# A change to a kernel

A Trainium2 kernel in raw Bass. Each change is traced through the code before it is run; then its result is given, and at the end why.

## The inputs

From the reference program:

~~~python
D_MODEL = 1024
BATCH = 1
SEQ = 256
DEPTH = 2
D_MIX = D_MODEL
HEAD_DIM = 64
RET_HEADS = 4
RET_WIDTH = RET_HEADS * HEAD_DIM
RET_CHUNK = 128
ROPE_BASE = 10000.0
NSA_HEADS = 8
NSA_KV_HEADS = 2
NSA_GROUP = NSA_HEADS // NSA_KV_HEADS
NSA_WIDTH = NSA_HEADS * HEAD_DIM
NSA_KV_WIDTH = NSA_KV_HEADS * HEAD_DIM
CMP_LEN = 32
CMP_STRIDE = 16
SEL_LEN = 64
N_SELECT = 16
WINDOW = 512
NSA_QBLOCK = 64
N_BRANCH = 3
FORCE_SCORE = 1.0e4
LRU_WIDTH = D_MIX - RET_WIDTH - NSA_WIDTH
LRU_BLOCKS = 4
LRU_BLOCK_DIM = LRU_WIDTH // LRU_BLOCKS
CONV_WIDTH = 4
LRU_C = 8.0
DEEPNORM_ALPHA = (2.0 * DEPTH) ** 0.25
DEEPNORM_BETA = (8.0 * DEPTH) ** -0.25
LN_EPS = 1e-5
IN_SIZES = (RET_WIDTH,) * 4 + (NSA_WIDTH,) + (NSA_KV_WIDTH,) * 6 + (NSA_WIDTH, NSA_HEADS * N_BRANCH, LRU_WIDTH, LRU_WIDTH)
D_IN = sum(IN_SIZES)
IN_SPLIT_POINTS = tuple(int(v) for v in np.cumsum(IN_SIZES)[:-1])
N_MIXERS = 2
DSW_GROUPS = ((128, 1), (512, 4), (2048, 16))
DSW_N_GROUPS = len(DSW_GROUPS)
def setup_inputs(seed=0):
    out = dict(first_inputs(seed))
    for name, value in second_inputs(seed + 1).items():
        if name != "x":
            out[name + "_2"] = value
    return out
def setup_inputs(seed=0):
    import zlib
    import numpy as np
    out = dict(_drawn_inputs(seed))
    spreads = {}
    factors = {'nsa_cmp_pos': 4.6,
     'lru_conv_b': 4.727,
     'lru_b_a': 8.0,
     'lru_b_x': 8.0,
     'norm_mix_2': 6.167,
     'norm_ffn_2': 3.516,
     'a_q_gain_2': 8.0,
     'a_k_gain_2': 8.0,
     'b_q_gain_2': 8.0,
     'b_k_gain_2': 8.0}
    for name, (base, spread) in spreads.items():
        noise = np.random.default_rng([zlib.crc32(name.encode()), seed]).standard_normal(out[name].shape)
        drawn = base * np.exp(spread * noise) if base else spread * noise
        out[name] = __import__('jax').numpy.asarray(drawn.astype(out[name].dtype))
    for name, factor in factors.items():
        out[name] = (out[name] * factor).astype(out[name].dtype)
    return out
~~~

## The kernel

This version passes the check below. Parts that the changes do not touch are left out, as marked.

~~~python
import math
from contextlib import ExitStack
import numpy as np
import concourse.bass as bass
from concourse import mybir
S = 256
TT = S // 128
D = 1024
KD = D // 128
HD = 64
LAYERS = 2
D_IN = 3352
# ... lines 13 to 15 left out
PW = 2848
# ... lines 17 to 39 left out
    row = np.arange(128)
# ... lines 41 to 58 left out
def laid_out(inputs):
# ... lines 60 to 66 left out
    a["lru_gates"] = gates.transpose(3, 4, 0, 1, 2, 5)
# ... lines 68 to 81 left out
def build(nc, dram, out):
    F = mybir.dt.float32
# ... lines 84 to 141 left out
        before = sum(d["last"] for d in BLOCKS[:b])
# ... lines 143 to 150 left out
    UNIT0 = [0, 16, 32, 40]
# ... lines 152 to 168 left out
    with ctx:
        def sb(name, shape, dt=F):
            return ctx.enter_context(nc.sbuf_tensor(name, shape, dt))
        def sem(name):
            return ctx.enter_context(nc.semaphore(name))
# ... lines 174 to 221 left out
        def cut(at, n, pattern=None, **sizes):
            v = area[:, at:at + n]
            return v.rearrange(pattern, **sizes) if pattern else v
        proj = cut(0, TT * PW, "p (t n) -> p t n", t=TT)
        R = TT * PW
        rot = cut(R, 1024, "p (t n) -> p t n", t=TT)
        ret_P = cut(R, 1536, "p (h n) -> p h n", h=4)
        rot_b = cut(R + 1536, 1024, "p (t n) -> p t n", t=TT)
        ret_T = cut(R + 1536, 1024, "p (c n) -> p c n", c=4)
        lru_w = cut(R + 2560, 2048, "p (k c n) -> p k c n", k=4, c=2)
        R += 4608
        nT = cut(R, 3072, "p (c n) -> p c n", c=12)
        R += 3072
        blk = cut(R, 1024, "p (v m n) -> p v m n", v=2, m=16)
        R += 1024
        cw = cut(R, 2048, "p (v m n) -> p v m n", v=2, m=16)
        R += 2048
        lru_T = cut(R, 1024, "p (c n) -> p c n", c=4)
# ... lines 240 to 246 stand in the diff
        k_bd = cut(BLK + 512, 32, "p (e n) -> p e n", e=2)
        k_c2 = cut(BLK + 576, 128, "p (c n) -> p c n", c=2)
        v_c = cut(BLK + 704, 64)
        cmp_L = cut(BLK + 768, 256)
        tmp_tok = cut(CW, 1024)
        held = cut(CW + 1024, 512)
        cmp_PT = cut(CW + 1536, 256)
        cmp_pos = cut(LRU_T, 32, "p (v m) -> p v m", v=2)
        RET_P = TT * PW
        ln_v = [cut(LRU_T, 1024), cut(RET_P, 1024)]
        ln_f = cut(RET_P + 1024, 16, "p (v k) -> p v k", v=2)
        ln_fs = cut(RET_P + 1040, 16, "p (v k) -> p v k", v=2)
# ... lines 259 to 262 left out
        qkv = cut(0, 9216, "p (t n) -> p t n", t=TT)
        sq = [cut(at, 1024, "p (t n) -> p t n", t=TT) for at in (9216, 13312, 14336, 15616, 10240, 11264, 3072)]
        stage = cut(10240, 3072, "p (s c n) -> p s c n", s=2, c=6)
        dil_P = cut(10240, 4608, "p (s n) -> p s n", s=4)
        dil_PT = cut(14848, 2304, "p (s n) -> p s n", s=6)
        block_st = cut(14848, 256, "p (s n) -> p s n", s=8)
        block_P = cut(13312, 1536, "p (s n) -> p s n", s=4)
        big_PT = cut(15616, 1536, "p (s n) -> p s n", s=4)
        bias_T = cut(17152, 1536)
        hot = cut(TT * PW + 4608, 384)
        allowed = cut(TT * PW + 4992, 768, "p (k n) -> p k n", k=2)
        vec = cut(TT * PW + 6144, 768, "p (k n) -> p k n", k=2)
        ps = [ctx.enter_context(nc.psum_tensor(f"ps{i}", [128, 512], F)) for i in (0, 1)]
        ps_mid = ctx.enter_context(nc.psum_tensor("ps_mid", [128, 2560], F))
        ps23, ps4, ps5, ps6 = ps_mid[:, 0:1024], ps_mid[:, 1024:1536], ps_mid[:, 1536:2048], ps_mid[:, 2048:2560]
        ps7 = ctx.enter_context(nc.psum_tensor("ps7", [128, 512], F))
        pair_bank = [ps6, ps7]
        nsa_bank = [ps4, ps5, ps23[:, 0:512], ps23[:, 512:1024], ps6, ps7]
        act_bank = [ps4, ps5, ps23[:, 0:512], ps23[:, 512:1024]]
# ... lines 282 to 339 left out
        s_ready = sem("s_ready")
        ttr_done = sem("ttr_done")
# ... lines 342 to 347 left out
        pt_a = sem("pt_a")
# ... lines 349 to 375 left out
        FOLD_BANK = [ps_mid[:, 512 * i:512 * i + 512] for i in range(5)] + [ps7]
        def bias_of(u):
            if u >= DSW_HEADS:
                return bias_T[:, S * (u % 4):S * (u % 4) + S]
            return bias_T[:, 768 * (u % 4):768 * (u % 4) + 768] if u % 4 < 2 else y[:, u % 4 - 2, 0:768]
        def folded(q, i, at):
            c0 = 1536 * (1 - q) + 256 * i + (0, 128, 1024)[at]
            step = (512, 512, 128)[at]
            return [qkv[:, :, c0 + step * j:c0 + step * j + 128] for j in range(2)], spread_columns(c0, step)
        def spread_columns(c0, step):
            v = qkv[:, 0:1, c0:c0 + 1]
# ... lines 387 to 392 stand in the diff
            s = u % 6
            return dil_P[:, s, :] if s < 4 else tables[:, 1152 * (s - 4):1152 * (s - 4) + 1152]
        def dil_scores(e):
            return ps_mid[:, 1280 * e:1280 * e + 768], ps_mid[:, 1280 * e + 768:1280 * e + 1152]
        NEEDS = {"in0": X0, "out0": Y0, "in1": X1, "out1": Y1, "dsw": DSW_U, "dswo": DSW_Y,
                 "up0": FFN0_U, "moba": MOBA_U, "mobao": MOBA_Y, "up1": FFN1_U}
        def bank_of(a, i):
            return act_bank[i]
        def qk_block(b):
            if BLOCKS[b]["name"] == "dsw":
                i = b - FIRST["dsw"]
# ... lines 404 to 406 left out
        def sums(b, half):
            if b == FIRST["dswo"]:
                return (ps4, ps5)[half]
            return ps23[:, 512 * half:512 * half + 512] if b == FIRST["mobao"] + 1 else ps[bank(b, half)]
        def t_bank(ph, u, g):
            return ps[u % 2] if ph == 2 else ps4
        def stage_plan(ph, p):
            return [(ps5[:, S * c:S * c + S], [0], c) for c in range(2)]
# ... lines 415 to 435 left out
        AHEAD_B = [2, 1] + [3, 3] * 4 + [2, 2] * 2 + [1, 1]
# ... lines 437 to 487 left out
        def _(pool):
# ... lines 489 to 491 left out
            def compression_operands(l):
# ... lines 493 to 503 left out
                if l == 0:
# ... lines 505 to 510 left out
                    for e in range(2):
                        for m in range(LAYERS):
                            for i in range(2):
                                pool.dma_start(gate_w[64 * e:64 * e + 64, m, i, :, 64 * e:64 * e + 64], dram["lru_gates"][e, :, m, i]).then_inc(gate_in, 16)
# ... lines 515 to 517 left out
            with nc.allow_non_contiguous_dma(reason="vectors of one element per partition"):
# ... lines 519 to 543 left out
                for u in range(DSW_HEADS + MOBA_HEADS):
                    g = UNIT0[2] + u
# ... lines 546 to 550 left out
                    elif DSW_HEADS <= u < DSW_HEADS + 4:
                        for half in range(2):
                            pool.wait_ge(acc_free[half], free_count(FIRST["moba"]))
                    else:
                        pool.wait_ge(ttr_done, g - 4 + 1)
# ... lines 556 to 564 left out
        def _(pe):
            def operand(b, half, k):
# ... lines 567 to 569 left out
                elif name in ("in1", "dsw") and b == FIRST[name]:
                    pe.wait_ge(at_lo, ACT0[NEEDS[name]] + 2 * half + k // 4 + 1)
                elif name in ("out0", "out1") and b == FIRST[name] and half == 0:
                    pe.wait_ge(at_lo, ACT0[NEEDS[name]] + Y_ORDER.index(k) // 2 + 1)
                elif b == FIRST[name] and half == 0:
                    a = NEEDS[name]
                    pe.wait_ge(at_lo, min(ACT0[a] + LRU_CHUNK[a] + k // 2 + 1, ACT0[a + 1]))
            def token_steps(b, half, ks):
# ... lines 578 to 582 left out
                for k in ks:
                    c = CHUNK0[b] + k // 4
                    first, last = d["first"] and k == order[0], d["last"] and k == order[-1]
                    if first and b == FIRST["mobao"] + 1:
                        pe.wait_ge(ttr_done, UNIT0[3] + MOBA_HEADS)
                    elif first and b == FIRST["dswo"]:
                        pe.wait_ge(ttr_done, UNIT0[2] + 8)
                    elif first and freed(b, half) > 1 and b != FIRST["dswo"] + 1:
# ... lines 591 to 593 left out
                    elif half == 0 and k == [t for t in order if t // 4 == k // 4][0]:
# ... lines 595 to 597 left out
                    elif k % 2 == 0:
# ... lines 599 to 602 left out
                    elif d["name"] == "mobao" and k < 4:
# ... lines 604 to 606 left out
                    elif d["use"] == "deepnorm":
# ... lines 608 to 617 left out
                    elif half == 1 and k % 4 == 3:
# ... lines 619 to 623 left out
            def feature_steps(b, j):
# ... lines 625 to 627 left out
                for f in range(4):
# ... lines 629 to 632 left out
                    for k in range(4 * j, 4 * j + 4):
# ... lines 634 to 643 left out
                        if k == 4 * j + 3:
                            if j == 1 and f % 2 == 1:
                                mm.then_inc(acc_ready, 1)
                            elif j == 0 and f == 3:
# ... lines 648 to 708 left out
            def bias_vectors():
                pe.wait_ge(hot_in, 16)
                pe.wait_ge(relb_in, 16)
                pe.matmul(ps7[0:24, 0:384], relb[:, :], hot[0:32], start=True, stop=True).then_inc(vec_ps, 1)
# ... lines 713 to 732 left out
            def retained_acts(l):
                pe.wait_ge(ret_done, l + 1)
                for q in range(4):
                    k, t = q // 2, q % 2
                    mm = pe.transpose(ps7[:, 128 * q:128 * q + 128], y[:, t, 128 * k:128 * k + 128], ident[:, :])
                mm.then_inc(at_ps, 1)
            def retention_transposes(l):
                pe.wait_ge(rot_done, l + 1)
                pe.wait_ge(lru_th, l + 1)
                for c in range(2):
                    for q in range(4):
                        p, t = q // 2, q % 2
                        mm = pe.transpose((ps7, ps5)[c][:, 128 * q:128 * q + 128],
                                          rot[:, t, 256 * c + 128 * p:256 * c + 128 * p + 128], ident[:, :])
                    mm.then_inc(stg_ps, 1)
            def retention_scores(l, heads):
                pe.wait_ge(stg_a, STG0[l] // 2 + 4)
                pe.wait_ge(stg_d, STG0[l] // 2 + 4)
                for h in heads:
                    p, e = h // 2, 64 * (h % 2)
                    q = ret_T[e:e + 64, p, :]
                    k = ret_T[e:e + 64, 2 + p, :]
                    o = (ps7, ps5)[h % 2]
                    if h >= 2:
                        pe.wait_ge(rs_sb, RET_HEADS * l + h - 1)
                    pe.matmul(o[:, 0:S], k[:, 0:128], q[:, :], start=True, stop=True)
                    pe.matmul(o[:, S:384], k[:, 128:256], q[:, 128:256], start=True, stop=True).then_inc(rs_ps, 1)
            def retention_output(l):
                pe.wait_ge(rs_sb, RET_HEADS * l + RET_HEADS)
                pe.wait_ge(rv_centred, l + 1)
                for h in range(RET_HEADS):
                    v = lambda t: proj[:, t, COL["rv"] + 64 * h:COL["rv"] + 64 * h + 64]
                    o1 = ps7[:, 128 * h + 64:128 * h + 128]
                    pe.matmul(o1, ret_P[:, h, 128:256], v(0), start=True, stop=False)
                    pe.matmul(o1, ret_P[:, h, 256:384], v(1), start=False, stop=True)
                    mm = pe.matmul(ps7[:, 128 * h:128 * h + 64], ret_P[:, h, 0:128], v(0), start=True, stop=True)
                mm.then_inc(ro_ps, 1)
            def nsa_pair_scores(l, p):
                c, br = p // 2, p % 2
# ... lines 772 to 787 stand in the diff
            def nsa_weight_transposes(l, u):
                pe.wait_ge(p_scaled, UNIT0[l] + u + 1)
                if u:
                    nsa_emptied(l, u - 1)
                for i, at in enumerate((S, 0, 128)):
                    mm = pe.transpose(ps4[:, 128 * i:128 * i + 128], nsa_weights(u)[:, at:at + 128], ident[:, :])
                mm.then_inc(t_ready, 1)
            def nsa_output(l, p):
                c, br = p // 2, p % 2
                if p == 0 and l:
                    pe.wait_ge(y_ready, 2 * l)
                if p == 4:
                    pe.wait_ge(held_done, l + 1)
                nsa_emptied(l, 2 * p)
                nsa_emptied(l, 2 * p + 1)
                o = ps6[:, S * (c % 2):S * (c % 2) + S]
# ... lines 804 to 812 stand in the diff
                if p == 0:
                    pe.wait_ge(qk_norm, 8)
                if p in (4, 5):
                    pe.wait_ge(qk_norm, 10 + 2 * (p - 4))
                if p:
                    staged(ph, p - 1)
                for c, (bank, _, _) in enumerate(stage_plan(ph, p)):
                    for t in range(2):
                        mm = pe.transpose(bank[:, 128 * t:128 * t + 128], qkv[:, t, 1024 * c + 128 * p:1024 * c + 128 * p + 128], ident[:, :])
                    mm.then_inc(stg_ps, 1)
            def staged(ph, p):
                s = STG0[ph] + len(stage_plan(ph, p)) * (p + 1)
# ... lines 825 to 839 left out
            def dil_pair_scores(p):
# ... lines 841 to 843 left out
                else:
                    pe.wait_ge(ttr_done, UNIT0[2] + 2 * p)
# ... lines 846 to 859 left out
            def part_emptied(u, g):
                engine, n = emptied_by(2, u, g)
                pe.wait_ge({"a": pt_a, "d": pt_d}[engine], n)
            def dil_transposes(u, g):
                if g:
                    part_emptied(u, g - 1)
                else:
                    pe.wait_ge(p_scaled, UNIT0[2] + u + 1)
                    if u >= 2:
                        part_emptied(u - 2, 2)
                for i, at in enumerate((768 + 128 * g, S * g, S * g + 128)):
                    mm = pe.transpose(t_bank(2, u, g)[:, 128 * i:128 * i + 128], dil_weights(u)[:, at:at + 128], ident[:, :])
                mm.then_inc(t_ready, 1)
            def dil_output(p, g):
                if g == 0 and p:
                    pe.wait_ge(pair_lo, p)
                o = ps7[:, S * (p % 2):S * (p % 2) + S]
# ... lines 877 to 886 left out
            def dilated():
# ... lines 888 to 893 left out
                def ahead(count):
                    for _ in range(count):
                        next(rest)
                ahead(21)
                for i in range(2):
                    for n in range(6):
                        fold(i, n)
                        ahead(1)
                dil_pair_scores(0)
                ahead(8)
# ... lines 904 to 942 left out
            def block_scores(p):
                staged(3, p)
                if p:
                    pe.wait_ge(ttr_done, UNIT0[3] + 2 * p)
                q = [stage[64 * e:64 * e + 64, p % 2, 0, :] for e in range(2)]
                k = [stage[64 * e:64 * e + 64, p % 2, 1, :] for e in range(2)]
                for e in range(2):
                    pe.matmul(ps23[:, 512 * e:512 * e + S], q[e][:, 128:256], k[e][:, :], start=True, stop=True)
                for e in range(2):
                    mm = pe.matmul(ps23[:, 512 * e + S:512 * e + 384], q[e][:, 0:128], k[e][:, 0:128], start=True, stop=True)
                mm.then_inc(s_ready, 2)
            def emptied(u):
                engine, n = emptied_by(3, u, 0)
                pe.wait_ge({"a": pt_a, "d": pt_d}[engine], n)
            def block_transposes(u):
                pe.wait_ge(p_scaled, UNIT0[3] + u + 1)
                if u:
                    emptied(u - 1)
                for i, at in enumerate((S, 0, 128)):
                    mm = pe.transpose(t_bank(3, u, 0)[:, 128 * i:128 * i + 128], block_P[:, u % 4, at:at + 128], ident[:, :])
                mm.then_inc(t_ready, 1)
            def block_output(p):
# ... lines 965 to 970 left out
                pt = [big_PT[:, (2 * p + e) % 4, :] for e in range(2)]
# ... lines 972 to 977 left out
            def block_attention():
# ... lines 979 to 991 left out
                def ahead(count):
                    for _ in range(count):
                        next(rest)
# ... lines 995 to 999 left out
                ahead(1)
                block_scores(0)
                ahead(1)
                stage_pair(3, 1)
                ahead(3)
                block_scores(1)
                ahead(3)
                for u in range(MOBA_HEADS):
                    ahead(BLOCK_A[u])
# ... lines 1009 to 1011 left out
                    ahead(BLOCK_B[u])
# ... lines 1013 to 1029 left out
            def nsa_transposes(l, chunks, before):
# ... lines 1031 to 1034 left out
                for c in chunks:
                    for q in range(4 if c < 4 else 2):
# ... lines 1037 to 1040 left out
                        elif c < 2:
                            src = proj[:, t, COL["nq"] + 128 * (2 * c + i):COL["nq"] + 128 * (2 * c + i) + 128]
                        else:
                            at = COL[("nkc", "nvc")[c - 2]] + 64 * i
                            for e in range(2):
                                mm = pe.matmul(nsa_bank[c][64 * e:64 * e + 64, 128 * q:128 * q + 128], proj[:, t, at:at + 64], ident[:, :], start=True, stop=True)
                            continue
                        mm = pe.transpose(nsa_bank[c][:, 128 * q:128 * q + 128], src, ident[:, :])
                    mm.then_inc(stg_ps, 1)
            def compress(l):
                pe.wait_ge(consts_in, 16 * 7)
                pe.wait_ge(cmp_blk, 2 * l + 2)
                pe.wait_ge(cw_in, 16 * 2 * (l + 1))
                pe.wait_ge(stg_d, STG0[l] // 2 + 3)
                for m in range(16):
                    for v in range(2):
                        mm = pe.matmul(ps7[32 * v:32 * v + 32, 64 * v:64 * v + 64], blk[:, v, m, :], cw[:, v, m, :], start=m == 0, stop=m == 15)
                mm.then_inc(cmp_raw, 1)
            def compressed_operands(l):
                pe.wait_ge(cmp_tok, l + 1)
                pe.transpose(ps7[:, 0:32], k_c2[0:32].rearrange("p c n -> p (c n)"), ident[0:32, 0:32])
                pe.matmul(ps7[:, 64:128], rep[:, :], v_c[0:32], start=True, stop=True).then_inc(cmp_kv, 1)
            def compressed_scores(l):
                pe.wait_ge(cmp_kv_used, l + 1)
                for t in range(TT):
                    for p in range(4):
                        mm = pe.matmul(ps7[:, 128 * t + 32 * p:128 * t + 32 * p + 32],
                                       nT[:, p, 128 * t:128 * t + 128],
                                       k_bd.rearrange("p e n -> p (e n)"), start=True, stop=True)
                mm.then_inc(cmp_s, 1)
            def compressed_transposes(l):
                pe.wait_ge(cmp_weighted, l + 1)
                for t in range(TT):
                    mm = pe.transpose(ps7[:, 128 * t:128 * t + 128], cmp_L[:, 128 * t:128 * t + 128], ident[:, :])
                mm.then_inc(cmp_t, 1)
            def compressed_output(l, i):
                pe.wait_ge(cmp_pt, l + 1)
                for c in (2 * i, 2 * i + 1):
                    for e in range(2):
                        mm = pe.matmul(ps6[64 * e:64 * e + 64, S * (c % 2):S * (c % 2) + S], v_bd[:, 2 * c + e, :],
                                       cmp_PT, start=False, stop=i == 0 and c == 1)
                if i == 0:
                    mm.then_inc(o_ready, 1)
            def lru_gates(l):
# ... lines 1085 to 1090 stand in the diff
                mm.then_inc(lru_z, 1)
            def hybrid(l):
                gemms(f"in{l}", 2)
                f, o = FIRST[f"in{l}"], FIRST[f"out{l}"]
                part(f + 2, 0)
                if l == 0:
                    pe.wait_ge(ident_in, 16)
                nsa_transposes(l, (0, 1), 2)
                part(f + 2, 1)
                nsa_transposes(l, (2, 3, 4), 2)
                def dense():
                    for b in range(f + 3, f + 7):
                        for j in range(2):
                            yield from chunk_steps(b, j)
                    yield from token_steps(o, 0, (0, 1, 6, 7))
                    yield from token_steps(o + 1, 0, (0, 1))
                rest = dense()
                def ahead(count):
                    for _ in range(count):
                        next(rest)
                ahead(4)
                nsa_transposes(l, (5,), 3)
# ... lines 1113 to 1134 stand in the diff
                    pass
                tokens(o, 0, (2, 3))
                tokens(o + 1, 0, (2, 3, 6, 7))
                for i in range(2):
                    tokens(o + i, 0, (4, 5))
                pair(o, lambda: normalized_acts(l, 0), (1, 1), 1, [1])
            def warm_up(count):
                for _ in range(count):
                    pe.matmul(ps7[:, 0:128], still, still, start=True, stop=True)
            still = st.rearrange("p a n -> p (a n)")
            pe.wait_ge(st_zero, 1)
# ... lines 1146 to 1157 left out
        def _(act):
            def split_hi(c):
# ... lines 1160 to 1168 left out
                act.activation(w_hi[:, c % RING, :, 0:n], w_raw[:, c % RAW, :, 0:n], ACT.Copy).then_inc(w_hi_done, 1)
            def hidden_hi(g):
                act.wait_ge(h_done, g + 1)
                k = (2 * (g % 16))
                act.activation(h_hi[:, k:k + 2, :].rearrange("p k n -> p (k n)"), y[:, 1, 512 * (g % 2):512 * (g % 2) + 512], ACT.Copy).then_inc(hh_done, 1)
            def take(b, half):
# ... lines 1175 to 1182 left out
                if d["use"] == "proj":
                    dst = proj if d["name"].startswith("in") else qkv
                    act.activation(dst[:, half, d["c0"]:d["c0"] + n], ps[at][:, 0:n], ACT.Copy,
                                   scale=1.0 if dst is proj else rstd[:, 0, half:half + 1]).then_inc(acc_free[at], 1)
                if d["use"] == "window":
                    act.activation(proj[:, half, d["c0"]:d["c0"] + 256], ps[at][:, 0:256], ACT.Copy)
# ... lines 1189 to 1191 left out
                if d["use"] == "qk":
# ... lines 1193 to 1195 left out
                    elif i == 2:
                        act.wait_ge(x_new, TT * LAYERS)
                    act.activation(qkv[:, half, d["c0"]:d["c0"] + n], ps[at][:, :], ACT.Copy)
                    act.activation(squares[:, half, :], ps[at][:, :], ACT.Square).then_inc(acc_free[at], 1)
                if d["use"] == "lru":
                    act.activation(lru_T[:, 2 * half:2 * half + 2, :].rearrange("p c n -> p (c n)"), ps[at][:, :], ACT.Copy).then_inc(acc_free[at], 1)
# ... lines 1202 to 1207 left out
            def after_half(b, half, also=None):
                if half == 0 and b == 0:
                    take(b, 0)
                elif half == 0 and b == 1:
                    take(b, 0)
                    splits(b, 0)
                elif half == 0:
# ... lines 1215 to 1244 left out
            def gemms(name, count=None, begin=None, also={}):
                for i, b in enumerate(blocks(name)[:count]):
# ... lines 1247 to 1250 left out
                    for half in range(2):
                        after_half(b, half, also.get((i, half)))
            def acts_hi(a, kts, gain=None, chunks=None, free=True):
                if a and free:
                    act.wait_ge(acc_ready, 2 * last_block[USED_BY[a - 1]] + 2)
                for i in range(kts // 2) if chunks is None else chunks:
                    act.wait_ge(at_ps, TRANS0[a] + i + 1)
                    to = operands(a, i)[0]
                    for k in range(2):
                        ins = act.activation(to[:, k, :], act_bank[i][:, S * k:S * k + S], ACT.Copy,
                                             scale=norm_g[:, gain, 2 * i + k:2 * i + k + 1])
                    ins.then_inc(at_hi, 1)
            def first_hi(i):
                act.wait_ge(x_in[i], 16)
                act.activation(operands(X0, i)[0].rearrange("p k n -> p (k n)"), first_acts(i), ACT.Copy).then_inc(at_hi, 1)
# ... lines 1266 to 1268 left out
            def normalized_scaled(l, t):
# ... lines 1270 to 1274 left out
                for i in (2 * t, 2 * t + 1):
                    act.wait_ge(at_ps, TRANS0[a] + i + 1)
                    if i >= 2:
                        act.wait_ge(at_lo, ACT0[a] + i - 1)
                    for k in range(4):
                        kt = 4 * (i % 2) + k
                        ins = act.activation(y[:, i % 2, 128 * k:128 * k + 128], act_bank[i][:, 128 * k:128 * k + 128],
                                             ACT.Identity, bias=gs[:, 1, kt:kt + 1], scale=gs[:, 0, kt:kt + 1])
                    ins.then_inc(scaled_done, 1)
                    act.wait_ge(scaled_done, 4 * l + i + 1)
                    act.activation(act_hi[:, 4 * (i % 2):4 * (i % 2) + 4, 128 * t:128 * t + 128],
# ... lines 1286 to 1292 stand in the diff
                        if c == 0:
                            act.wait_ge(stg_ps, stage_count(ph, p, i))
                            g = gs[0]
                            act.activation(stage[:, p % 2, 2 * g:2 * g + 2 * len(gs):2, :],
                                           bank[:, 0:S * len(gs)].rearrange("p (g n) -> p g n", n=S), ACT.Copy,
                                           scale=qk_gain[:, 1:2]).then_inc(stg_a, 1)
                def softmax(u):
                    gu = UNIT0[ph] + u
                    act.wait_ge(ttr_done, gu + 1)
                    w1, w0 = S, 128
                    dn = den[:, gu % 16, :]
                    p, m = weights(u), ttr[:, u % 4, :]
                    act.activation(p[:, 0:w1], p[:, 0:w1], ACT.Exp, bias=m[:, 1:2], scale=-1.0, accum_out=dn[:, 1:2])
                    act.activation(p[:, w1:w1 + w0], p[:, w1:w1 + w0], ACT.Exp, bias=m[:, 0:1],
                                   scale=-1.0, accum_out=dn[:, 0:1]).then_inc(p_ready, 1)
# ... lines 1308 to 1314 stand in the diff
                    softmax(0)
                if start == "second":
                    staged(1)
                    softmax(1)
                if start == "both":
                    softmax(0)
                    softmax(1)
                if start == "next":
                    staged(1)
                if start == "second pair":
                    softmax(2)
                    softmax(3)
# ... lines 1327 to 1344 left out
            def dil_high(p):
                act.wait_ge(pair_ps, p + 1)
                act.activation(act_hi[:, p, :], ps7[:, S * (p % 2):S * (p % 2) + S], ACT.Copy).then_inc(pair_hi, 1)
            def dilated():
                f = FIRST["dsw"]
                def folds(i, ns=(0, 2, 4)):
                    for n in ns:
                        act.wait_ge(fold_ps, 6 * i + n + 1)
                        act.activation(folded(True, i, n // 2)[1], FOLD_BANK[n].rearrange("p (j t n) -> p j t n", j=2, t=2), ACT.Copy,
                                       scale=qk_gain[:, 0:1]).then_inc(fold_a, 1)
                def softmax(u):
                    gu = UNIT0[2] + u
                    act.wait_ge(ttr_done, gu + 1)
# ... lines 1358 to 1361 left out
                def transposed(u, g):
                    act.wait_ge(t_ready, PCH0[2] + 6 * (u // 2) + 2 * g + u % 2 + 1)
                    act.activation(dil_PT[:, 2 * g + u % 2, :], t_bank(2, u, g)[:, 0:384], ACT.Copy).then_inc(pt_a, 1)
# ... lines 1365 to 1405 left out
            def pair_high(p):
# ... lines 1407 to 1410 left out
                act.activation(hi[:, at, :], pair_bank[p % 2][:, 0:S], ACT.Copy).then_inc(pair_hi, 1)
# ... lines 1412 to 1428 left out
            def nsa_transposed(l, c):
                act.wait_ge(stg_ps, STG0[l] + c + 1)
                at, k = ((0, 2), None, (4, 2), None, (8, 1))[c]
                act.activation(nT[:, at:at + k, :].rearrange("p c n -> p (c n)"), nsa_bank[c][:, 0:S * k], ACT.Copy,
# ... lines 1433 to 1436 left out
            def hybrid(l):
# ... lines 1438 to 1461 left out
                def front6():
                    act.wait_ge(cmp_t, l + 1)
                    act.activation(cmp_PT, ps7[:, 0:256], ACT.Copy).then_inc(cmp_pt, 1)
# ... lines 1465 to 1469 left out
                def hook7():
                    lru_gates(l)
                def front8():
                    act.wait_ge(o_ready, 2 * l + 1)
                    act.activation(held, ps6[:, :], ACT.Copy).then_inc(held_done, 1)
                def hook8():
                    take(b + 3, 0)
                    act.wait_ge(stg_ps, STG0[l] + 7)
                    act.activation(ret_T[:, 0:2, :].rearrange("p c n -> p (c n)"), ps7[:, :], ACT.Copy).then_inc(stg_a, 1)
# ... lines 1479 to 1482 left out
                def hook11():
# ... lines 1484 to 1486 left out
                    act.activation(ret_squares, ps7[:, :], ACT.Square).then_inc(ro_squares, 1)
# ... lines 1488 to 1500 left out
            def mixed_hi(l, i):
                if i == 0:
                    act.wait_ge(at_ps, TRANS0[(Y0, Y1)[l]] + 1)
                    act.activation(ret_parts[0], ps7[:, :], ACT.Copy).then_inc(at_hi, 1)
                else:
                    act.wait_ge(y_ready, 2 * l + i)
                    act.wait_ge(acc_ready, 2 * last_block[f"in{l}"] + 2)
                    act.activation(act_hi[:, 2 * i:2 * i + 2, :].rearrange("p k n -> p (k n)"), nsa_gate(i - 1), ACT.Copy).then_inc(at_hi, 1)
            ret_squares = tmp_tok[:, 512:1024]
            lru_gate_out = y[:, :, 768:1024]
            def lru_gates(l):
                act.wait_ge(lru_z, l + 1)
                for i in range(2):
                    for c in range(2):
                        act.activation(lru_w[:, 1 + i, c, :], (ps7, ps5)[i][:, S * c:S * c + S], ACT.Tanh,
                                       bias=lru_hb[:, l, i, c:c + 1], scale=0.5)
                act.activation(lru_gate_out, lru_T[:, 2:4, :], ACT.Tanh, scale=0.5).then_inc(lru_th, 1)
# ... lines 1518 to 1526 left out
            def lru_operand(l):
                act.wait_ge(lru_y, l + 1)
                act.activation(lru_parts[0], lru_w[:, 1, :, :].rearrange("p c n -> p (c n)"), ACT.Copy).then_inc(at_hi, 1)
# ... lines 1530 to 1540 left out
            def head_hi(k):
                act.wait_ge(first_in[k], 16)
                act.activation(w_hi[:, k // 4, k % 4, :], w_raw[:, k // 4, k % 4, :], ACT.Copy).then_inc(w_hi_done, 1)
# ... lines 1544 to 1572 left out
        def _(dve):
# ... lines 1574 to 1613 left out
            def take(b, half):
# ... lines 1615 to 1643 left out
                elif d["use"] == "qk" and half == 1:
# ... lines 1645 to 1676 left out
            def after_half(b, half, also=None):
# ... lines 1678 to 1680 left out
                elif half == 0:
# ... lines 1682 to 1713 left out
            def gemms(name, count=None, begin=None, also={}):
                for i, b in enumerate(blocks(name)[:count]):
# ... lines 1716 to 1724 left out
                    for half in range(2):
                        after_half(b, half, also.get((i, half)))
                    if b == BIAS_BLOCK:
                        bias_vectors()
            def bias_vectors():
                dve.wait_ge(vec_ps, 1)
                dve.wait_ge(allowed_in, 16)
                dve.tensor_tensor(vec[0:24, 0, :], ps7[0:24, 0:384], allowed[0:24, 0, :], ALU.add)
                dve.tensor_tensor(vec[0:16, 1, :], ps7[0:16, 0:384], allowed[0:16, 1, :], ALU.add).then_inc(vec_sb, 1)
# ... lines 1734 to 1737 left out
            def lru_params():
# ... lines 1739 to 1744 left out
                e, s1, s2, pl = lam_exp[:, :], lam_p[:, 0], lam_p[:, 1], lam_p[:, 2]
                done(dve.tensor_scalar(s2, e, 2.0, None, ALU.add))
                done(dve.reciprocal(s1, s2))
                done(dve.tensor_tensor(s1, s1, e, ALU.mult))
                done(dve.tensor_tensor(s2, s1, s1, ALU.mult))
# ... lines 1750 to 1752 left out
                done(dve.scalar_tensor_tensor(out=pl, in0=pl, scalar=1.0, in1=s1, op0=ALU.add, op1=ALU.mult))
# ... lines 1754 to 1786 left out
            def units(ph, n, hooks={}, start=None):
                weights = nsa_weights if ph < 2 else lambda u: block_P[:, u % 4, :]
                PT = big_PT
# ... lines 1790 to 1795 left out
                                dve.wait_ge(stg_a, STG0[ph] // 2 + p + 1)
                            g = gs[0]
                            dve.tensor_copy(stage[:, p % 2, 2 * g + 1:2 * g + 2 * len(gs):2, :],
                                            bank[:, 0:S * len(gs)].rearrange("p (g n) -> p g n", n=S)).then_inc(stg_d, 1)
                def logits(u):
                    gu = UNIT0[ph] + u
                    dve.wait_ge(s_ready, gu + 1)
                    if u >= 4:
                        dve.wait_ge(t_ready, PCH0[ph] + u - 4 + 1)
                    if ph < 2:
                        m1, m0 = causal[:, :], causal[:, 128:256]
                    else:
# ... lines 1808 to 1814 stand in the diff
                                             op0=ALU.add, op1=ALU.min, accum_out=ttr[:, u % 4, 0:1]).then_inc(ttr_done, 1)
                def scaled(u):
                    gu = UNIT0[ph] + u
                    r, p = rden[:, u % 4, :], weights(u)
                    dve.wait_ge(p_ready, gu + 1)
                    done(dve.reciprocal(r, den[:, gu % 16, :]))
                    dve.tensor_scalar(p[:, 0:S], p[:, 0:S], r[:, 1:2], None, ALU.mult)
                    dve.tensor_scalar(p[:, S:384], p[:, S:384], r[:, 0:1], None, ALU.mult).then_inc(p_scaled, 1)
                def gated_pair(u):
                    gu = UNIT0[ph] + u
                    r = rden[:, u % 4:u % 4 + 2, :]
# ... lines 1826 to 1833 left out
                def transposed(u):
                    if emptied_by(ph, u, 0)[0] == "d":
                        dve.wait_ge(t_ready, PCH0[ph] + u + 1)
                        dve.tensor_copy(PT[:, u % 4, :], t_bank(ph, u, 0)[:, 0:384]).then_inc(pt_d, 1)
# ... lines 1838 to 1884 left out
            def dil_low(p):
                dve.wait_ge(pair_hi, p + 1)
                dve.tensor_tensor(act_lo[:, p, :], ps7[:, S * (p % 2):S * (p % 2) + S], act_hi[:, p, :].bitcast(F), ALU.subtract).then_inc(pair_lo, 1)
            def dilated():
# ... lines 1889 to 1893 left out
                def logits(u):
                    gu = UNIT0[2] + u
# ... lines 1896 to 1904 left out
                    ins.then_inc(ttr_done, 1)
                def scaled(u):
                    gu = UNIT0[2] + u
# ... lines 1908 to 1912 left out
                def transposed(u, g):
                    dve.wait_ge(t_ready, PCH0[2] + 6 * (u // 2) + 2 * g + u % 2 + 1)
                    dve.tensor_copy(dil_PT[:, 2 * g + u % 2, :], t_bank(2, u, g)[:, 0:384]).then_inc(pt_d, 1)
# ... lines 1916 to 1976 left out
            def decay_scores(l, h):
                dve.wait_ge(rs_ps, RET_HEADS * l + h + 1)
                o = (ps7, ps5)[h % 2]
# ... lines 1980 to 1985 left out
            ret_o = ps7.rearrange("p (h d) -> p h d", d=HD)
# ... lines 1987 to 1994 left out
                dve.tensor_tensor(rv, rv, spread(st[:, 1, 0:1], [(4, 2), (1, 4), (0, HD)]), ALU.subtract).then_inc(rv_centred, 1)
            def retention_norm(l):
                dve.wait_ge(ro_squares, l + 1)
                done(dve.tensor_reduce(out=st[:, 5, 0:8], in_=squ, axis=AX, op=ALU.add))
                rsqrt(st[:, 5, 0:8], 4.0 / HD, 4.0e-5, st[:, 6, 0:8])
            def retention_gated(l):
                dve.wait_ge(tanh_done, 3 * l + 1)
                done(gate_silu(l, 0, 256, COL["rg"]))
                done(dve.tensor_tensor(cen, ret_o, spread(st[:, 6, 0:1], [(1, 8), (0, HD)]), ALU.mult))
                dve.tensor_tensor(spread(y[:, 0, 0:1], [(HD, 4), (D, 2), (1, HD)]), cen.rearrange("p (h t) d -> p h t d", t=2),
                                  spread(proj[:, 0, COL["rg"]:COL["rg"] + 1], [(HD, 4), (PW, 2), (1, HD)]), ALU.mult).then_inc(ret_done, 1)
            def nsa_transposed(l, chunks):
                for c in chunks:
                    dve.wait_ge(stg_ps, STG0[l] + c + 1)
                    at, k = (None, (2, 2), None, (6, 2), None, (10, 1))[c]
                    dve.tensor_scalar(nT[:, at:at + k, :].rearrange("p c n -> p (c n)"), nsa_bank[c][:, 0:S * k],
                                      HD ** -0.5 if c == 1 else 1.0, None, ALU.mult).then_inc(stg_d, 1)
            def compression_rows(l):
                for v in range(2):
                    dve.memset(spread(blk[:, v, 0, 15:16], [(32, 16), (16, 2), (1, 1)]), 0.0)
                dve.wait_ge(stg_a, STG0[l] // 2 + 2)
                dve.wait_ge(stg_d, STG0[l] // 2 + 2)
                dve.wait_ge(pos_in, 16 * (l + 1))
                for v in range(2):
                    for e in range(2):
                        r = slice(64 * e, 64 * e + 64)
                        ins = dve.tensor_tensor(
                            spread(blk[r, v, 0, 0:1], [(32, 16), (16, 2), (1, N_CMP)]),
                            spread(nT[r, 4 + 2 * v, e:e + 1], [(2, 16), (S, 2), (16, N_CMP)]),
                            spread(cmp_pos[r, v, 0:1], [(1, 16), (0, 2), (0, N_CMP)]), ALU.add)
                    ins.then_inc(cmp_blk, 1)
            def compressed_rows(l):
                dve.wait_ge(cmp_raw, l + 1)
                dve.tensor_copy(k_c2[0:32], spread(ps7[0:32, 0:1], [(0, 2), (1, HD)]))
                dve.tensor_copy(v_c[0:32], ps7[32:64, 64:128]).then_inc(cmp_tok, 1)
            def compressed_operands(l):
                dve.wait_ge(cmp_kv, l + 1)
                dve.tensor_tensor(k_bd, spread(ps7[:, 0:1], [(16, 2), (1, 16)]),
                                  spread(half_of[:, 0:1], [(1, 2), (0, 16)]), ALU.mult)
                dve.tensor_tensor(v_bd, spread(ps7[:, 64:65], [(0, 8), (1, HD)]),
                                  spread(head_of[:, 0:1], [(1, 8), (0, HD)]), ALU.mult).then_inc(cmp_kv_used, 1)
            def compressed_logits(l):
# ... lines 2037 to 2039 left out
                done(dve.tensor_tensor(lv, ps7[:, 0:256].rearrange("p (t h n) -> p t h n", t=2, h=8),
# ... lines 2041 to 2053 left out
            def hybrid(l):
# ... lines 2055 to 2083 left out
                def hook8():
                    lru_gate(l)
                    dve.wait_ge(stg_ps, STG0[l] + 8)
                    dve.tensor_copy(ret_T[:, 2:4, :].rearrange("p c n -> p (c n)"), ps5[:, :]).then_inc(stg_d, 1)
# ... lines 2088 to 2121 left out
            def mixed_lo(l, i):
                a = (Y0, Y1)[l]
                dve.wait_ge(at_hi, ACT0[a] + Y_TILES.index(i) + 1)
                if i == 0:
                    dve.tensor_tensor(ret_parts[1], ps7[:, :], ret_parts[0].bitcast(F), ALU.subtract).then_inc(at_lo, 1)
# ... lines 2127 to 2263 left out
~~~

## The check

Each version is built for the chip and then run in the instruction-level simulator with its race detector on. The run must end, and the outputs must be finite and agree with the reference within bounds. A version can fail by a data race, a semaphore race, a deadlock, NaN or inf, wrong values, a read of memory that it has not written, or a refusal by the build. The simulator fills memory that was never written with NaN and refuses most reads of bytes that still belong to an earlier tile. The race detector takes semaphore waits and drains, with what follows from them, as order. Queue order serves between TensorE's matmuls and transposes, except in the row-tile case below; on another engine it does not order a compute instruction's write after an earlier compute instruction's read, whatever the distance. It also counts as data races, when nothing orders them, two engines on one PSUM bank and 32-partition quadrant, reads included; two matmuls from different row tiles of one tiling mode into one bank and quadrant; and two Pool instructions in which different Q7 cores both read or both write the same 16 partitions, the cores being counted from each operand's start partition. A wait on an engine's compute instruction covers its earlier compute instructions. Most reads of SBUF or PSUM bytes last written under another tensor's name are refused, padding included.

## Change 1, to the kernel above

~~~diff
--- before.py
+++ after.py
@@ -240,7 +240,7 @@
         R += 1024
         nsa_P = cut(R, 768, "p (s n) -> p s n", s=2)
         R += 768
-        nsa_PT = cut(R, 768, "p (s n) -> p s n", s=2)
+        nsa_PT = [cut(R, 768, "p (s n) -> p s n", s=2), cut(R - 8704 + 1024, 768, "p (s n) -> p s n", s=2)]
         assert R + 768 <= AREA
         BLK, CW, LRU_T = R - 4864, R - 3840, R - 1792
         v_bd = cut(BLK, 512, "p (h n) -> p h n", h=8)
@@ -387,6 +387,13 @@
             return bass.AP(v.tensor, v.offset, [v.ap[0], [step, 2], [4608, 2], [1, 128]])
         def nsa_weights(u):
             return nsa_P[:, u % 4, :] if u % 4 < 2 else y[:, u % 4 - 2, 256:640]
+        def nsa_turned(u):
+            return nsa_PT[u // 2 % 2][:, u % 2, :]
+        def nsa_scores(u):
+            if u < 10:
+                at = 512 * (u % 2) + S * (u // 2 % 2)
+                return ps23[:, at:at + S], ps5[:, 128 * (u % 4):128 * (u % 4) + 128]
+            return ps23[:, 512 * (u % 2):512 * (u % 2) + S], ps23[:, 512 * (u % 2) + S:512 * (u % 2) + 384]
         def nsa_gate(i):
             return proj[:, i, COL["ng"]:COL["ng"] + 512]
         def dil_weights(u):
@@ -772,16 +779,16 @@
                 if p == 0:
                     pe.wait_ge(stg_a, STG0[l] // 2 + 3)
                     pe.wait_ge(stg_d, STG0[l] // 2 + 2)
-                else:
-                    pe.wait_ge(ttr_done, UNIT0[l] + 2 * p)
+                elif p > 1:
+                    pe.wait_ge(ttr_done, UNIT0[l] + 2 * p - (2 if p < 5 else 0))
                 if p == 1:
                     pe.wait_ge(stg_d, STG0[l] // 2 + 3)
                 q = [nT[64 * e:64 * e + 64, c, :] for e in range(2)]
                 k = [nT[64 * e:64 * e + 64, 8 + 2 * br, :] for e in range(2)]
                 for e in range(2):
-                    pe.matmul(ps23[:, 512 * e:512 * e + S], q[e][:, 128:256], k[e][:, :], start=True, stop=True)
+                    pe.matmul(nsa_scores(2 * p + e)[0], q[e][:, 128:256], k[e][:, :], start=True, stop=True)
                 for e in range(2):
-                    mm = pe.matmul(ps23[:, 512 * e + S:512 * e + 384], q[e][:, 0:128], k[e][:, 0:128], start=True, stop=True)
+                    mm = pe.matmul(nsa_scores(2 * p + e)[1], q[e][:, 0:128], k[e][:, 0:128], start=True, stop=True)
                 mm.then_inc(s_ready, 2)
             def nsa_emptied(l, u):
                 pe.wait_ge(pt_a, emptied_by(l, u, 0)[1])
@@ -804,9 +811,9 @@
                 c0 = COL[("nvs", "nvw")[br]]
                 v = lambda t, e: proj[:, t, c0 + 64 * e:c0 + 64 * e + 64]
                 for e in range(2):
-                    pe.matmul(o[64 * e:64 * e + 64, :], v(0, e), nsa_PT[:, e, 0:S], start=p % 4 == 0, stop=False)
+                    pe.matmul(o[64 * e:64 * e + 64, :], v(0, e), nsa_turned(2 * p + e)[:, 0:S], start=p % 4 == 0, stop=False)
                 for e in range(2):
-                    mm = pe.matmul(o[64 * e:64 * e + 64, 128:S], v(1, e), nsa_PT[:, e, S:384], start=False, stop=p == 7)
+                    mm = pe.matmul(o[64 * e:64 * e + 64, 128:S], v(1, e), nsa_turned(2 * p + e)[:, S:384], start=False, stop=p == 7)
                 if p == 7:
                     mm.then_inc(o_ready, 1)
             def stage_pair(ph, p):
@@ -1085,6 +1092,7 @@
                 pe.wait_ge(gate_in, 16 * 8)
                 pe.wait_ge(lru_xc, 2 * l + 2)
                 pe.wait_ge(cmp_pt, l + 1)
+                pe.wait_ge(ttr_done, UNIT0[l] + 10)
                 for i in range(2):
                     for c in range(2):
                         mm = pe.matmul((ps7, ps5)[i][:, S * c:S * c + S], gate_w[:, l, i, c, :], lru_w[:, 0, c, :], start=True, stop=True)
@@ -1113,22 +1121,29 @@
                 nsa_pair_scores(l, 0)
                 ahead(3)
                 nsa_pair_scores(l, 1)
+                nsa_pair_scores(l, 2)
                 ahead(3)
-                small = {6: lambda: compressed_transposes(l), 7: lambda: lru_gates(l), 9: lambda: retention_scores(l, (0, 1)), 10: lambda: retention_scores(l, (2, 3)),
-                         11: lambda: retention_output(l)}
+                small = {7: lambda: lru_gates(l), 9: lambda: (nsa_pair_scores(l, 6), retention_scores(l, (0, 1))), 10: lambda: retention_scores(l, (2, 3))}
+                between = {6: lambda: compressed_transposes(l), 11: lambda: retention_output(l)}
                 late = {0: lambda: compress(l), 1: lambda: compressed_operands(l), 2: lambda: compressed_scores(l),
-                        7: lambda: compressed_output(l, 0), 8: lambda: retention_transposes(l),
-                        10: lambda: compressed_output(l, 1), 14: lambda: retained_acts(l)}
+                        8: lambda: retention_transposes(l), 14: lambda: retained_acts(l)}
+                scores = {3: (3, 4), 7: (5,), 11: (7,)}
                 for u in range(16):
                     ahead(AHEAD_A[u])
                     nsa_weight_transposes(l, u)
                     if u in small:
                         small[u]()
-                    ahead(AHEAD_B[u])
-                    if u % 2:
-                        nsa_output(l, u // 2)
-                        if u // 2 + 2 < 8:
-                            nsa_pair_scores(l, u // 2 + 2)
+                    ahead(1)
+                    if u in between:
+                        between[u]()
+                    ahead(AHEAD_B[u] - 1)
+                    for q in scores.get(u, ()):
+                        nsa_pair_scores(l, q)
+                    if u % 4 == 3:
+                        for q in (u // 2 - 1, u // 2):
+                            nsa_output(l, q)
+                    if u in (7, 11):
+                        compressed_output(l, u // 4 - 1)
                     if u in late:
                         late[u]()
                 for _ in rest:
@@ -1286,7 +1301,7 @@
                                    y[:, i % 2, 0:512].rearrange("p (k n) -> p k n", n=128), ACT.Copy).then_inc(at_hi, 1)
             def units(ph, n, hooks={}, start=None, front={}):
                 weights = nsa_weights if ph < 2 else lambda u: block_P[:, u % 4, :]
-                PT = nsa_PT if ph < 2 else big_PT
+                PT = nsa_turned if ph < 2 else lambda u: big_PT[:, u % 4, :]
                 def staged(p):
                     plan = stage_plan(ph, p)
                     for i, (bank, gs, c) in enumerate(plan):
@@ -1308,7 +1323,7 @@
                 def transposed(u):
                     if emptied_by(ph, u, 0)[0] == "a":
                         act.wait_ge(t_ready, PCH0[ph] + u + 1)
-                        act.activation(PT[:, u % (2 if ph < 2 else 4), :], t_bank(ph, u, 0)[:, 0:384], ACT.Copy).then_inc(pt_a, 1)
+                        act.activation(PT(u), t_bank(ph, u, 0)[:, 0:384], ACT.Copy).then_inc(pt_a, 1)
                 if start == "stage":
                     staged(0)
                 if start == "first":
@@ -1808,7 +1823,7 @@
                         bu = u + DSW_HEADS
                         dve.wait_ge(bias_in[bu % 4], 16 * (bu // 4 + 1))
                         m1, m0 = spread(bias_of(bu)[:, 255:256], [(-1, S)]), spread(bias_of(bu)[:, 127:128], [(-1, 128)])
-                    s1, s0 = [ps23[:, 512 * (u % 2) + a:512 * (u % 2) + b] for a, b in ((0, S), (S, 384))]
+                    s1, s0 = nsa_scores(u) if ph < 2 else [ps23[:, 512 * (u % 2) + a:512 * (u % 2) + b] for a, b in ((0, S), (S, 384))]
                     dve.tensor_tensor_reduce(out=weights(u)[:, 0:S], in0=s1, in1=m1, scale=-1.0, scalar=3.0e38,
                                              op0=ALU.add, op1=ALU.min, accum_out=ttr[:, u % 4, 1:2])
                     dve.tensor_tensor_reduce(out=weights(u)[:, S:384], in0=s0, in1=m0, scale=-1.0, scalar=3.0e38,
~~~

### Trace

1. The hunks, in order.
 - Layout: `nsa_PT` becomes a list, the old 768 columns at `R` plus 768 columns at `R - 8704 + 1024`.
 - Helpers: `nsa_turned(u)` picks the list entry by `u // 2 % 2`. `nsa_scores(u)` puts units below 10 into half-banks of `ps23` and quarters of `ps5`.
 - PE scores: pair 1 loses its `ttr_done` wait, pairs 2 to 4 wait for two fewer, and outputs go through `nsa_scores`.
 - PE output: reads `nsa_turned`.
 - `lru_gates`: gains a `ttr_done` wait at `UNIT0[l] + 10`.
 - `hybrid`: scores are issued earlier, outputs go two pairs at a time, and the small jobs move.
 - ACT: `PT` becomes a function.
 - DVE `logits`: reads `nsa_scores(u)`.

2. Layout by hand. `TT * PW` = 5696, and after `R += 4608` R is 10304. `nT` is 10304..13376 in twelve chunks of 256, `blk` runs to 14400, `cw` to 16448 and `lru_T` to 17472. `nsa_P` runs to 18240, so R = 18240. The old names confirm this: `BLK` = 18240 - 4864 = 13376 and `CW` = 14400. The new buffer starts at 18240 - 8704 + 1024 = 10560 and ends at 11328.
 What owns 10560..11328? It is `nT[:, 1]`, `nT[:, 2]` and `nT[:, 3]`. ACT's `nsa_transposed` writes chunks 0 and 1 (`at, k = (0, 2)`), and DVE writes 2 and 3 (`(2, 2)`). These are the transposed queries. `q = [nT[64 * e:64 * e + 64, c, :] ...]` with `c = p // 2` reads chunk 1 for pairs 2 and 3, chunk 2 for pairs 4 and 5, and chunk 3 for pairs 6 and 7.

3. Are those queries dead when the buffer is first written? Units 2 and 3 are the first with `u // 2 % 2` equal to 1. ACT's `transposed(2)` writes 10560..10944 and `transposed(3)` writes 10944..11328. Pairs 0, 1 and 2 are scored before the loop. `scores = {3: (3, 4), 7: (5,), 11: (7,)}` and the entry at 9 read chunks 1 to 3 afterwards.
 Pair 3 is issued at u = 3, after `nsa_weight_transposes(l, 3)` has called `nsa_emptied(l, 2)`. Chunk 1 (10560..10816) has therefore already been replaced by unit 2's weights. The values are finite but wrong, on every schedule.

4. Is the overlap ordered for pair 4? It reads `q[e][:, 128:256]` of chunk 2, columns 10944..11072, which is where `transposed(3)` writes. PE's own wait here is `ttr_done` at `UNIT0[l] + 6`, i.e. DVE's `logits(5)`, whose shown waits are `s_ready` and `t_ready`. The `pt_a` wait for unit 3 comes only in `nsa_output(l, 1)`, after the scores. The dense steps in between have left-out waits, so an accidental order cannot be excluded. No printed line supplies one, so a second race is likely here.

5. PSUM places. `ps_mid[:, 0:1024]` is two banks of 512 fp32, as the Trainium skill's PSUM page gives 512 fp32 per bank. From `at = 512 * (u % 2) + S * (u // 2 % 2)`:
 - unit 0: columns 0..256, bank 0
 - unit 1: 512..768, bank 1
 - unit 2: 256..512, bank 0
 - unit 3: 768..1024, bank 1
 - unit 4: 0..256, bank 0 again
 The second parts of units 0 to 3 all lie in the single bank `ps5`, 128 columns each. Columns are disjoint, but neighbouring pairs share every bank.

6. Can PE write pair 1 or 2 while DVE reads an earlier pair? Pair 0 ends with `mm.then_inc(s_ready, 2)`, and `logits(0)` may then read bank 0 columns 0..256 and `ps5` columns 0..128. Pair 1 now waits only for `stg_d` at `STG0[l] // 2 + 3`, the third DVE transposed copy. Where that copy sits relative to `logits(0)` is left out, although PE issues its transposes before pair 0.
 Pair 2 does not depend on that placement. It waits for `ttr_done` at `UNIT0[l] + 2`, so units 0 and 1 have been read. Pair 1's `s_ready` lets DVE run `logits(2)`, reading bank 0 columns 256..512 and `ps5` 256..384. Meanwhile pair 2 writes bank 0 columns 0..256 and `ps5` 0..128. `nsa_pair_scores(l, 2)` follows pair 1 immediately on PE, with no wait on `ttr_done` 3 or 4.
 All 128 partitions are read, so the quadrants coincide. The PSUM page says two engines on one bank and quadrant collide even at disjoint columns. The check counts that as a data race. Nothing orders DVE's read of unit 2 against PE's write of unit 4.

7. Middle trips. At u = 3, pair 3 waits for 4 and pair 4 for 6. Pair 3 writes units 6 and 7 while units 4 and 5 may be under read in the same banks, and pair 4 does the same against units 6 and 7. The old wait, `UNIT0[l] + 2 * p`, held PE until the previous pair was fully read. The new one holds it only for the pair before that, which protects columns but not banks. Pairs 5 to 7 keep the full count.

8. Deadlock? Pair 5 at u = 7 needs `ttr_done` 10, i.e. units 8 and 9, scored by pair 4 at u = 3. `logits(9)` needs `t_ready` of unit 5, already issued. `lru_gates` at u = 7 needs the same count. Pair 6 at u = 9 needs 12: pair 5 is out and `logits(11)` needs unit 7. Pair 7 at u = 11 needs 14: pair 6 is out and `logits(13)` needs unit 9. These printed counts contain no cycle.

9. Remaining places. `ps5` in `lru_gates` is freed of units 8 and 9 by the added wait. From unit 10 on, scores stay inside `ps23`, away from `ps5`. `PT(u)` for `ph` 3 gives the same `big_PT` slice as before. The new operands are ordinary SBUF and PSUM slices within one bank per matmul, so the build has no evident objection.

10. Weighing. The `nsa_PT` overlay corrupts queries for certain, but that shows only when outputs are compared. The bank sharing of step 6 is met earlier, at pairs 1 and 2 of the first layer, and lacks any ordering wait. The overlay race of step 4 points the same way. The forecast is a data race reported on the PSUM banks of `ps23` or `ps5`, with wrong values behind it.

Verdict before the run: it fails with a data race (chance of passing: 2 in 100).

### Result

The version failed with a data race.

~~~text
PsumBankConflict: PSUM bank conflict (core 0): PE WRITE(ps_mid) and the earlier PE WRITE(ps_mid) both use PSUM bank 5, partitions 0-31, and nothing orders them: the earlier instruction is PE instruction #213 and engine PE is only synchronized with PE instructions through #184. PSUM collision: two Tensor Engine matmuls from different row tiles (stationary operands at SBUF partitions 0 and 64, tiling mode 64x128) write the same PSUM bank quadrant (partitions 0-127 and 0-127) without ordering. The PE array runs different row tiles of one tiling mode concurrently; on trn2 this is NRT error 1004 (PSUM_COLLISION) at 4 or more fp32 columns per matmul and silently wrong sums at 1-2 columns.
Prior Instruction I-724 :  PE Matmult out=[dt.float32@ps_mid_set+1536:[[2560, 128], [1, 128]]] in=[dt.float32@area_set+12352:[[19008, 64], [1, 128]], dt.float32@area_set+10304:[[19008, 64], [1, 128]]] start_tensor_calc=True stop_tensor_calc=True tile_size=(64, 128) tile_position=(0, 0) 
Current Instruction I-725 :  PE Matmult out=[dt.float32@ps_mid_set+1664:[[2560, 128], [1, 128]]] in=[dt.float32@area_set+1228864:[[19008, 64], [1, 128]], dt.float32@area_set+1226816:[[19008, 64], [1, 128]]] start_tensor_calc=True stop_tensor_calc=True tile_size=(64, 128) tile_position=(64, 0)  update:S[s_ready]+=2
~~~

## Trying a fix

The message names two PE writes of pair 0 in bank 5, `ps5`: I-724 at column 1536 from row tile 0, I-725 at 1664 from row tile 64. `nsa_scores(0)[1]` and `nsa_scores(1)[1]` are quarters of that bank, and queue order does not serve across row tiles. The old places kept `e` in separate banks. This repair takes one bank per row tile and, for steps 6 and 7, none shared with a pair still being read. `ps6` is idle until `nsa_output(l, 0)` at u = 3, so pair 1 can take `ps5` and `ps6`, the others `ps23`. Then only pair 2 may wait for two fewer, and pair 4 moves to u = 5. Steps 2 and 3's overlay also needs mending: 18240 - 6912 = 11328 is `nT[:, 4:7]`, consumed before `compress`.

~~~diff
--- before.py
+++ after.py
@@ -241,5 +241,5 @@
         nsa_P = cut(R, 768, "p (s n) -> p s n", s=2)
         R += 768
-        nsa_PT = [cut(R, 768, "p (s n) -> p s n", s=2), cut(R - 8704 + 1024, 768, "p (s n) -> p s n", s=2)]
+        nsa_PT = [cut(R, 768, "p (s n) -> p s n", s=2), cut(R - 7936 + 1024, 768, "p (s n) -> p s n", s=2)]
         assert R + 768 <= AREA
         BLK, CW, LRU_T = R - 4864, R - 3840, R - 1792
@@ -391,7 +391,7 @@
             return nsa_PT[u // 2 % 2][:, u % 2, :]
         def nsa_scores(u):
-            if u < 10:
-                at = 512 * (u % 2) + S * (u // 2 % 2)
-                return ps23[:, at:at + S], ps5[:, 128 * (u % 4):128 * (u % 4) + 128]
+            if u in (2, 3):
+                o = (ps5, ps6)[u % 2]
+                return o[:, 0:S], o[:, S:384]
             return ps23[:, 512 * (u % 2):512 * (u % 2) + S], ps23[:, 512 * (u % 2) + S:512 * (u % 2) + 384]
         def nsa_gate(i):
@@ -781,5 +781,5 @@
                     pe.wait_ge(stg_d, STG0[l] // 2 + 2)
                 elif p > 1:
-                    pe.wait_ge(ttr_done, UNIT0[l] + 2 * p - (2 if p < 5 else 0))
+                    pe.wait_ge(ttr_done, UNIT0[l] + 2 * p - (2 if p < 3 else 0))
                 if p == 1:
                     pe.wait_ge(stg_d, STG0[l] // 2 + 3)
@@ -1093,5 +1093,5 @@
                 pe.wait_ge(lru_xc, 2 * l + 2)
                 pe.wait_ge(cmp_pt, l + 1)
-                pe.wait_ge(ttr_done, UNIT0[l] + 10)
+                pe.wait_ge(ttr_done, UNIT0[l] + 4)
                 for i in range(2):
                     for c in range(2):
@@ -1128,5 +1128,5 @@
                 late = {0: lambda: compress(l), 1: lambda: compressed_operands(l), 2: lambda: compressed_scores(l),
                         8: lambda: retention_transposes(l), 14: lambda: retained_acts(l)}
-                scores = {3: (3, 4), 7: (5,), 11: (7,)}
+                scores = {3: (3,), 5: (4,), 7: (5,), 11: (7,)}
                 for u in range(16):
                     ahead(AHEAD_A[u])
~~~

Row tiles now use separate banks, and each pair waits for the reads in the banks it reuses. Pair 2 waits for the count that pair 1 needed before the loop. `compress` precedes the `t_ready` of unit 2, so the overlay follows the reads of chunks 4 to 6. The main risk is a deadlock: pair 6 waits for 12 before `retention_scores`, and the Vector engine's order of hooks is left out. The moved `compressed_transposes` carries a similar risk. Chance of passing: 66 in 100.

The patched version failed with a data race.

~~~text
RaceCondition: Single-core race (core 0)
WRITE(hid) without proper synchronization with prior op WRITE(area) which is Activation instruction #110, but this WRITE is only synchronized with Activation instructions through #107.
Prior Instruction I-6578 : ACT Activation wait:S[t_ready]>=15 out=[dt.float32@area_set+11328:[[19008, 128], [1, 384]]] in=[dt.float32@ps_mid_set+1024:[[2560, 128], [1, 384]], 0, 1, 0] func=ActivationFunctionType.Copy  update:S[pt_a]++1
Current Instruction I-6580 : ACT Activation wait:S[at_ps]>=1 out=[dt.float32r@hid_set+11328:[[16384, 128], [1, 512]]] in=[dt.float32@ps7_set:[[512, 128], [1, 512]], 0, 1, 0] func=ActivationFunctionType.Copy  update:S[at_hi]++1
~~~

### A second try, on top of the first

The bank fault of the first try is gone. The run reached unit 14 of layer 0, where `t_ready` >= 15, and shows a fault of the chosen place that the first one hid. I-6578 is ACT's `transposed(14)`, writing `area` 11328..11712. I-6580 is `mixed_hi(0, 0)`, writing 512 columns of `hid` at 11328, its `at_hi` and `ps7` operand matching `ret_parts[0]`. So `hid` names the same bytes, and the overlay must be empty by then. Its `at_ps` comes from `retained_acts` at u = 14, before `transposed(15)` fills 11712..12096 and before `nsa_output(l, 7)` reads. A wait alone cannot mend that. Units 14 and 15 must use the first buffer, which needs pair 6 output at its old place, u = 13. The overlay's last readers are then pair 5 at u = 11, ahead of `at_ps`.

~~~diff
--- before.py
+++ after.py
@@ -389,5 +389,5 @@
             return nsa_P[:, u % 4, :] if u % 4 < 2 else y[:, u % 4 - 2, 256:640]
         def nsa_turned(u):
-            return nsa_PT[u // 2 % 2][:, u % 2, :]
+            return nsa_PT[u // 2 % 2 if u < 14 else 0][:, u % 2, :]
         def nsa_scores(u):
             if u in (2, 3):
@@ -1140,7 +1140,6 @@
                     for q in scores.get(u, ()):
                         nsa_pair_scores(l, q)
-                    if u % 4 == 3:
-                        for q in (u // 2 - 1, u // 2):
-                            nsa_output(l, q)
+                    for q in {3: (0, 1), 7: (2, 3), 11: (4, 5), 13: (6,), 15: (7,)}.get(u, ()):
+                        nsa_output(l, q)
                     if u in (7, 11):
                         compressed_output(l, u // 4 - 1)
~~~

`nsa_output` waits for `pt_a`, and `at_ps` follows pair 5's output on PE, so ACT's write to `hid` is ordered after both the overlay's writes and its reads. Pair 6's output precedes the transposes of unit 14, so the first buffer is free again. Outputs keep their order in `ps6`. What remains is another tensor lying on 11328..12096 through a left-out line, or a fault in layer 1; no printed line shows either. Chance of passing: 82 in 100.

The patched version passed the check.

The run confirms the patched version in the simulator only (it was not run on a chip). The patch cures both reported faults; no hunk was tested alone. It gives up pair 4's early scores, pair 6's joint output and the column-sharing layout. The opening of the second try is wrong in two points. The bank fault was that of change 1, and the first try removed it. The place at 11328 was new with the first try, so no earlier fault had hidden its overlap with `hid`. "Units 14 and 15 must use the first buffer" is too strong: any free place would serve. The `ttr_done` wait in `lru_gates` could go, since `nsa_weight_transposes(l, 7)` already waits for `p_scaled` of unit 7.

## Why change 1 failed

The deciding rule is in the check and the Trainium skill's PSUM page: two TensorE writes from different row tiles of one tiling mode into one bank and quadrant, with nothing to order them, collide even at disjoint columns. The original kernel wrote `ps23[:, 512 * e + S:512 * e + 384]`, one bank per `e`.

The second fault has its own rule: a lent place must be past its borrower's last write and last read before its owner, under whatever name, writes it again, and queue order on ACT does not serve for this in the check. Before the change the weights had columns of their own within `hybrid`, `R` to `R + 768`, so the question did not arise there between the parts of `hybrid`.

A chip would be harmed by the first fault: the PSUM page measured error 1004 at 4 or more fp32 columns, and here there are 128.

The trace in hindsight. The forecast was right, but by a wrong cause: steps 6 and 7 blame PE against DVE across pairs, while the first message names two PE matmuls inside pair 0.

Step 5 came closest ("all lie in the single bank `ps5`, 128 columns each") but never asked about row tiles. Step 10 names the right banks, and its "met earlier, at pairs 1 and 2" holds against the overlay, but its forecast rests on that race, while the collision met first is in pair 0, units 0 and 1.

The PE/DVE race of step 6, its repeat for pair 4 in step 7 and the overwritten queries of step 3 follow from printed lines; no run reported them. The patched version has none of them. Pair 1 uses `ps5` and `ps6`, pairs from 3 on wait for `2 * p`, and 11328 lies just past query chunks 0 to 3. Step 4's race, called likely, partly rested on left-out waits. So does step 7's claim for pair 3: PE has by then waited for `p_scaled` of unit 3, and whether DVE reads units 4 and 5 before that is decided in left-out lines.

Step 2 asked who owns the overlay's columns under `area` alone. The second run showed that `hid` lies on the same memory, which matters for any new place.

To carry over. When a change moves matmul outputs to other PSUM columns, list the stationary operand's start partition beside each output's bank: with K=64 operands at partitions 0 and 64, the two halves of a pair need separate banks, separate quadrants or an ordering wait or explicit drain, even at disjoint columns. Here each output covers all four quadrants, so separate quadrants cannot serve; the bank, a wait or an explicit drain can keep them apart. When it moves a buffer, list the later readers and writers of those bytes under every name.
